# A change to a kernel

A Trainium2 kernel in raw Bass. Each change is traced through the code before it is run; then its result is given, and at the end why.

## The inputs

From the reference program:

~~~python
D_MODEL = 1024
BATCH = 1
SEQ = 256
DEPTH = 1
GRID_W = 64
CTX_LEN = 256
DN_HEADS = 8
DN_HEAD_DIM = 128
DN_WIDTH = DN_HEADS * DN_HEAD_DIM
SHORT_CONV = 5
CHUNK = 64
POOL_GROUPS = 4
POOL_WINDOWS = (2, 4, 8, 16)
POOL_WIDTH = D_MODEL
POOL_GROUP_DIM = POOL_WIDTH // POOL_GROUPS
D_MIX = DN_WIDTH + POOL_WIDTH
PROJ_SIZES = (3 * DN_WIDTH, 4 * DN_HEADS, DN_WIDTH, POOL_WIDTH, POOL_WIDTH)
D_PROJ = sum(PROJ_SIZES)
PROJ_SPLITS = tuple(int(s) for s in np.cumsum(PROJ_SIZES)[:-1])
EPS = 1e-6
DEPTH_2 = 2
N_MIXERS = 2
N_A = (DEPTH_2 + 1) // 2
N_B = DEPTH_2 // 2
N_MOD = 9
D_FF = 2816
CONV_DIM = D_MODEL
CONV_W = 3
MLA_HEADS = 8
QK_NOPE = 128
QK_ROPE = 64
QK_HEAD = QK_NOPE + QK_ROPE
V_HEAD = 128
Q_LORA = 256
KV_LORA = 128
ROPE_BASE = 10000.0
QK_SCALE = QK_HEAD ** -0.5
Q_BLOCK = 128
_drawn_inputs = setup_inputs
def setup_inputs(seed=0):
    out = dict(first_inputs(seed))
    for name, value in second_inputs(seed + 1).items():
        if name != "x":
            out[name + "_2"] = value
    return out
def setup_inputs(seed=0):
    import zlib
    import numpy as np
    out = dict(_drawn_inputs(seed))
    spreads = {}
    factors = {'b_mod': 4.547,
     'ctx_2': 4.112,
     'mla_g_qa_2': 8.0,
     'mla_g_kva_2': 6.451,
     'mla_g_q_2': 8.0,
     'mla_g_k_2': 8.0}
    for name, (base, spread) in spreads.items():
        noise = np.random.default_rng([zlib.crc32(name.encode()), seed]).standard_normal(out[name].shape)
        drawn = base * np.exp(spread * noise) if base else spread * noise
        out[name] = __import__('jax').numpy.asarray(drawn.astype(out[name].dtype))
    for name, factor in factors.items():
        out[name] = (out[name] * factor).astype(out[name].dtype)
    return out
~~~

## The kernel

This version passes the check below. Parts that the changes do not touch are left out, as marked.

~~~python
from contextlib import ExitStack
import numpy as np
import concourse.bass as bass
from concourse import mybir
F32 = mybir.dt.float32
F32R = mybir.dt.float32r
ACT = mybir.ActivationFunctionType
ALU = mybir.AluOpType
AX_X = mybir.AxisListType.X
P = 128
D = 1024
KT = D // P
L = 256
T = 2 * L
HEADS = 8
# ... lines 16 to 18 left out
EPS = 1e-6
CONV = 5
# ... lines 21 to 23 left out
NOPE, ROPE = 128, 64
QK_HEAD = NOPE + ROPE
TILES_PER_CHUNK = 8
CHUNK = TILES_PER_CHUNK * P
RING = 3
BANKS = 6
MOD_BANK, MISC_BANK = 6, 7
# ... lines 31 to 34 left out
N_FFN = 2 * (2 * HALF + HALF * KT // TILES_PER_CHUNK)
CH_FFN = [CH_OUT + N_OUT, 0, 0, 0]
# ... lines 37 to 40 left out
CH_MLA = CH_FFN[2] + N_FFN
# ... lines 42 to 48 left out
MOD_GROUPS = 11
MOD_TILES = MOD_COLS // P
# ... lines 51 to 59 left out
LATE_TURNS = {("ffn", 0): (0, 0, 2, None), ("sc", 0): (4, 4, 3, 7), ("ffn", 1): (5, 0, 7, 8), ("ffn", 2): (5, 4, 0, 9), ("mla", 0): (4, 4, 0, 10)}
def mod2(layer, vector):
    return 24 + 72 * layer + 8 * vector
class Cols:
# ... lines 64 to 68 left out
    CONV = 73
# ... lines 70 to 72 left out
    G_Q = 220
    G_K = 222
    A_LOG = 224
    DT_BIAS = 225
    BIAS = 226
    SEL = 226 + MOD_GROUPS * MOD_TILES + 24
    N = SEL + 7 + 32
class Const:
    IDENT, ONES = range(2)
    INCL = (2, 3)
    STRICT = (4, 5)
    LEVEL = (6, 13)
# ... lines 85 to 93 stand in the diff
           ("u", 3), ("z_dn", 1), ("z_dn", 2), ("u", 4), ("z_dn", 3), ("pool", 0), ("u", 5), ("z_dn", 4), ("z_dn", 5),
           ("u", 6), ("z_dn", 6), ("z_dn", 7), ("u", 7), ("z_pool", 4), ("z_pool", 5), ("z_pool", 6), ("z_pool", 7),
           ("pool", 1)]
# ... lines 97 to 106 left out
    before = [0] * (N_CHUNKS + 1)
# ... lines 108 to 143 left out
        for half in range(2):
            stage(("ffn", n, half), CH_FFN[n] + half * N_FFN // 2,
                  [Together(FFN_FIRST, 8)] + [8] * (2 * HALF - FFN_FIRST) + [HALF] * KT)
    before[N_CHUNKS] = count
    return before, stages, groups_before
CHUNK_BEFORE, GROUP_DONE, GROUPS_BEFORE = mark_plan()
def two_block_kernel(nc, stream, modstream, tokens, ctx2, conds, cols_in, consts_in, rope_tab, count_in, out):
    ctx = ExitStack()
    def sem(name):
        return ctx.enter_context(nc.semaphore(name))
    class Scope:
        def __enter__(self):
            self.stack = ExitStack()
            return self
        def __exit__(self, *_):
            self.stack.close()
        def __call__(self, name, shape, dt=F32):
            return self.stack.enter_context(nc.sbuf_tensor(name, shape, dt))
    def sb(name, shape, dt=F32):
        return ctx.enter_context(nc.sbuf_tensor(name, shape, dt))
    h = sb("h", [P, KT, T])
    w_raw = sb("w_raw", [P, RING, CHUNK])
    w_hi = sb("w_hi", [P, RING, CHUNK], F32R)
    w_lo = sb("w_lo", [P, RING, CHUNK], F32R)
    cols = sb("cols", [P, Cols.N])
    mods = sb("mods", [P, MOD_GROUPS * MOD_TILES, 2])
    consts = sb("consts", [P, Const.N, P])
    gains = sb("gains", [P, 7, KT, 2])
    gates = sb("gates", [P, 6, KT, 2])
    with Scope() as s:
        n_hi = s("n_hi", [P, KT, T], F32R)
        n_lo = s("n_lo", [P, KT, T], F32R)
    gdn_names = ["dec", "a", "at", "inner", "outer", "xt", "t1", "rhs", "vnew", "pt", "qdec", "ktok"]
    W = [{}, {}]
    with Scope() as s:
# ... lines 179 to 185 stand in the diff
                W[d][name] = W[d][room][:, 2 * at:2 * at + 2, :].rearrange("p a b -> p (a b)")\
                    .rearrange("p (j c) -> p j c", j=4)
# ... lines 188 to 192 left out
    with Scope() as s:
# ... lines 194 to 233 left out
    with Scope() as s:
        nt = s("nt", [P, 2, T])
        sq_acc = s("sq_acc", [P, T])
        rstd = s("rstd", [P, T])
# ... lines 238 to 244 left out
        with Scope() as s2:
            cq = s2("cq", [P, 2, L])
            ckv = s2("ckv", [P, T])
            kr = s2("kr", [P, T])
# ... lines 249 to 266 stand in the diff
    mod_full = [sem(f"mod_full{i}") for i in range(3)]
    recur_full = [sem(f"recur_full{i}") for i in range(RECUR_RING)]
# ... lines 269 to 277 left out
    w_lo_ready = sem("w_lo_ready")
    linear_done = sem("linear_done")
    groups_read = sem("groups_read")
    cond_ready = sem("cond_ready")
    mod_used = sem("mod_used")
# ... lines 283 to 289 stand in the diff
    rstd_ready = sem("rstd_ready")
    rstd_spread = sem("rstd_spread")
    scaled = sem("scaled")
# ... lines 293 to 300 left out
    def C(i, rows=P):
        return consts[0:rows, i, :]
    def col(i, n=1):
        return cols[:, i:i + n]
    BLK, PAIR = 32, 64
# ... lines 306 to 315 left out
    def step(ins):
        dve_count[0] += 1
        ins.then_inc(dve_step, 1)
        nc.vector.wait_ge(dve_step, dve_loop[0] + dve_count[0])
# ... lines 320 to 324 left out
    def mod_buffer(p):
        if p < MOD_EARLY:
            return mod_raw[:, p % 3, :], mod_full[p % 3], 16 * (p // 3 + 1)
        if p < MOD_LATE:
            n, slot = divmod(p - MOD_EARLY, RECUR_RING)
            room = mod_raw[:, slot, :] if slot < 3 else w_raw[:, slot - 3, :]
# ... lines 331 to 333 left out
    def load_mod(sp, p):
        g, k, half = mod_where(p)
        room, full, _ = mod_buffer(p)
        sp.dma_start(room, modstream[g * MOD_PARTS + 2 * k + half]).then_inc(full, 16)
# ... lines 338 to 341 left out
    def stream_loads(sp, first, last):
        while first < last and first % RING:
            sp.wait_ge(w_lo_ready, first - RING + 1)
# ... lines 345 to 402 left out
        at = CH_FFN[0] + RING
        for first, after, turn in ((CH_FFN[0], CH_SC, ("sc", 0)), (CH_SC, CH_FFN[1], ("ffn", 1)),
                                   (CH_FFN[1], CH_FFN[2], ("ffn", 2)), (CH_FFN[2], CH_MLA, ("mla", 0))):
# ... lines 406 to 439 left out
    def product3(pe, out_ap, tile, hi, lo, start, stop, before_low=None):
        slot, j = tile // TILES_PER_CHUNK % RING, tile % TILES_PER_CHUNK
        wh, wl = w_hi[:, slot, j * P:(j + 1) * P], w_lo[:, slot, j * P:(j + 1) * P]
        nc.tensor.matmul(out_ap, wl, hi, start=start, stop=False)
        nc.tensor.matmul(out_ap, wh, hi, start=False, stop=False)
        if before_low is not None:
            before_low()
        return nc.tensor.matmul(out_ap, wh, lo, start=False, stop=stop)
    def linear(pe, key, sizes, first_chunk, rhs, width, group0=0, chunk_off=0, group_off=0,
               before=None, after=None):
        tile = first_chunk * TILES_PER_CHUNK
        first = group0
# ... lines 452 to 472 left out
    def mod_part(pe, p):
        g, k, half = mod_where(p)
        room, full, count = mod_buffer(p)
# ... lines 476 to 503 left out
    def dve_mod_bias(dve, g, b=MISC_BANK):
        dve.wait_ge(mod_turned, g + 1)
        turned = bank[b][:].rearrange("p (b j c) -> p j b c", b=4, j=4)[:, :, :, 0:2]
        t0 = g * MOD_TILES
        bias = col(Cols.BIAS + t0, MOD_TILES).rearrange("p (j b) -> p j b", j=4)
# ... lines 509 to 514 left out
    NORMS = [(Cols.NORM_GAIN, M_SHIFT, M_SCALE)]
# ... lines 516 to 520 left out
    def dve_gain(dve, i):
        gain, _, scale = NORMS[i]
# ... lines 523 to 529 left out
        tiles = width // P
# ... lines 531 to 538 left out
        tiles = width // P
# ... lines 540 to 545 left out
    def dve_mean_square(dve, m, width):
        rows = norm_rows(width)
# ... lines 548 to 555 left out
    def dve_norm(dve, i, m, width, before=None):
# ... lines 557 to 585 left out
    def pe_norm(pe, key, m, width, name, summed=True):
# ... lines 587 to 596 left out
    def act_norm(act, i, m, width, copied=None):
# ... lines 598 to 602 left out
        for k in range(KT):
            act.wait_ge(scaled, KT * i + k + 1)
            for c, s_ in sides(width):
                last = nc.scalar.activation(n_hi[:, k, s_], nt[:, k % 2, s_], ACT.Identity,
                                            bias=mods[:, shift + k, c:c + 1])
# ... lines 608 to 624 left out
    def split_ahead(act, i, chunk_off=0, mark_off=0, turn_off=0):
        c = i + AHEAD
        act.wait_ge(raw_full[c % RING], 16 * (c // RING + 1) + turn_off)
        if i >= 1:
            act.wait_ge(linear_done, CHUNK_BEFORE[i] + mark_off)
        nc.scalar.copy(w_hi[:, c % RING, :], w_raw[:, c % RING, :]).then_inc(w_hi_ready, 1)
# ... lines 631 to 717 left out
        kind, hd = KQ_ITEMS[j]
        rows, first = (rk, 4 * hd) if kind == "k" else (rq, 2 * hd)
# ... lines 720 to 733 left out
        before = pe_operands(pe, 0)
# ... lines 735 to 1032 left out
    a_pair, a_xt, a_dist = (sem(f"a_{n}") for n in ("pair", "xt", "dist"))
# ... lines 1034 to 1038 left out
    for r_ in range(len(ROUNDS)):
# ... lines 1040 to 1054 left out
    def tok(t):
        return slice(t * P, (t + 1) * P)
# ... lines 1057 to 1064 left out
    def packed(b, rows=slice(0, P), width=PAIR, at=0):
        return bank[b][rows, at:at + 4 * width].rearrange("p (j c) -> p j c", j=4)
    def upper(b, rows=slice(0, P), width=PAIR):
        return packed(b, rows, width, at=L)
# ... lines 1069 to 1227 left out
                        last = nc.tensor.matmul(upper(b0 + 1, blk(dst), BLK)[:, j], w["at"][blk(src), j, blk(dst)],
                                                w["xc"][blk(src), j, in_half(src)], start=True, stop=True)
# ... lines 1230 to 1252 left out
                    last = nc.tensor.matmul(upper(b0 + 1, hi)[:, j], w["at"][lo, j, hi], w["xc"][lo, j],
                                            start=True, stop=True)
# ... lines 1255 to 1386 left out
        def values(r):
            for n, d, t, hs, b0, gc in per_batch(r):
                if r:
                    if ROUNDS[r - 1][0] < 3:
                        pool.wait_ge(g_st, n - 1)
                    else:
                        pool.wait_ge(g_vn, n - 1)
                tt(W[d]["rhs"][:], v_tok[:, t, hs], beta_of(t, gc), ALU.mult).then_inc(p_rhs, 1)
# ... lines 1395 to 1507 left out
            turned_groups(r, "first")
# ... lines 1509 to 1544 left out
            turned_groups(r, "half")
# ... lines 1546 to 1553 left out
            turned_groups(r, "last")
# ... lines 1555 to 1572 left out
        sem(n) for n in ("o_sq", "o_summed", "o_ms", "o_rs", "o_n", "y_hi_ready", "y_lo_ready"))
# ... lines 1574 to 1614 left out
        for hd in range(HEADS):
# ... lines 1616 to 1664 left out
    def dve_out(dve):
# ... lines 1666 to 1679 left out
        def out_low(i):
            dve.wait_ge(y_hi_ready, 5 + i)
            nc.vector.tensor_tensor(y_pair(y_lo, 4 + i), o_pairs[i], y_pair(y_hi, 4 + i).bitcast(F32),
                                    ALU.subtract).then_inc(y_lo_ready, 1)
# ... lines 1684 to 1698 left out
        for kt in range(KT):
# ... lines 1700 to 1727 left out
    def pe_ffn(pe, n):
        i, m, _, hid0 = FFNS[n]
        w, key, first = ffn_width(n), ("ffn", n, 0), CH_FFN[n]
        pe_norm(pe, key, m, w, ("ffn", n), summed=n > 0)
        turned = LATE_TURNS.get(("ffn", n), (None,))[-1]
        operands = pe_operands(pe, i)
# ... lines 1734 to 1750 left out
    def act_ffn(act, n):
        i, m, _, hid0 = FFNS[n]
        w, key = ffn_width(n), ("ffn", n, 0)
        g0 = GROUPS_BEFORE[key]
# ... lines 1755 to 1780 left out
        for c, s_ in sides(w):
# ... lines 1782 to 1787 left out
    def dve_ffn(dve, n):
        i, m, gate, hid0 = FFNS[n]
        w, key = ffn_width(n), ("ffn", n, 0)
        g0 = GROUPS_BEFORE[key]
# ... lines 1792 to 1794 left out
        dve_norm(dve, i, m, w, before=None if n else final_norm)
# ... lines 1796 to 1806 left out
        before = dve_count[0]
# ... lines 1808 to 1832 left out
        operands = pe_operands(pe, i)
# ... lines 1834 to 1845 left out
    def act_sc(act):
        i, m, _, hid0 = SC
        g0 = GROUPS_BEFORE["sc"]
        act_norm(act, i, m, T)
        def high(ct):
            act.wait_ge(groups_read, g0 + 3 * ct + 3)
            nc.scalar.copy(g_hi[:, ct, :], prod[:, ct % 2, :]).then_inc(hid_hi, 1)
        for j in range(N_SC):
            for g in finished(j, SC_FIRST):
# ... lines 1855 to 1857 left out
                act.wait_ge(linear_done, GROUP_DONE["sc"][g])
                if ct >= 2:
                    act.wait_ge(groups_read, g0 + 3 * ct - 4)
                nc.scalar.copy(silu[:, ct % 2, :], bank[(g0 + g) % BANKS][:]).then_inc(gate_ready, 1)
# ... lines 1862 to 1866 left out
    def dve_sc(dve):
        i, m, gate, hid0 = SC
        g0 = GROUPS_BEFORE["sc"]
# ... lines 1870 to 1879 left out
        for ct in range(KT):
            dve.wait_ge(gate_ready, hid0 + ct + 1)
            dve.wait_ge(linear_done, GROUP_DONE["sc"][3 * ct + 1])
            nc.vector.tensor_tensor(sc_pad[:, ct % 2, :, 1:1 + L],
                                    silu[:, ct % 2, :].rearrange("p (a t) -> p a t", a=2),
                                    bank[(g0 + 3 * ct + 1) % BANKS][:].rearrange("p (a t) -> p a t", a=2),
                                    ALU.mult).then_inc(groups_read, 2)
            dve.wait_ge(groups_read, g0 + 3 * ct + 2)
# ... lines 1888 to 1893 left out
            dve.wait_ge(linear_done, GROUP_DONE["sc"][3 * ct + 2])
            if ct >= 2:
                dve.wait_ge(hid_lo, hid0 + ct - 1)
            nc.vector.tensor_tensor(prod[:, ct % 2, :], sc_conv[:], bank[(g0 + 3 * ct + 2) % BANKS][:],
                                    ALU.mult).then_inc(groups_read, 1)
            if ct:
                low(ct - 1)
        low(KT - 1)
        for d in range(KT):
# ... lines 1903 to 1917 stand in the diff
    def mla_done(g):
        return GROUP_DONE["mla"][g]
    def pe_mla(pe):
        i, m, _, _ = MLA
        g0 = GROUPS_BEFORE["mla"]
# ... lines 1923 to 1925 left out
        linear(pe, "mla", [Together(MLA_FIRST, KT)], CH_MLA,
# ... lines 1927 to 1929 left out
        for j in range(2):
            last = nc.tensor.matmul(bank[MISC_BANK][:, 0:L], C(Const.ONES), a_sq[:, j, 0:L],
# ... lines 1932 to 1934 left out
        nc.tensor.matmul(bank[MOD_BANK][:], C(Const.ONES), a_sq[:, 2, :], start=True, stop=True)\
            .then_inc(l_summed, 1)
        def wait_lora(g, k):
# ... lines 1938 to 1945 stand in the diff
        pe.wait_ge(rope_t, 1)
        pe.wait_ge(l_ms, 1)
        nc.tensor.matmul(bank[MISC_BANK][:, 0:L], tab(Rope.PERM, P), kr[:, 0:L], start=True, stop=True)\
# ... lines 1949 to 2043 stand in the diff
               before=wait_out)
    def act_mla(act):
        i, m, _, _ = MLA
        g0 = GROUPS_BEFORE["mla"]
        act_norm(act, i, m, T, 10)
        act.dma_start(rope[:], rope_tab[:]).then_inc(rope_in_sem, 16)
        def read(g, dest, w):
            act.wait_ge(linear_done, mla_done(g))
            nc.scalar.copy(dest, bank[(g0 + g) % BANKS][:, 0:w]).then_inc(groups_read, 1)
# ... lines 2053 to 2056 left out
        def latent(n, w, parts):
            act.wait_ge(l_ms, n + 1)
            nc.scalar.activation(a_rstd[:, n, 0:w], a_rstd[:, n, 0:w], ACT.Sqrt).then_inc(l_rs, 1)
            for j in parts:
                act.wait_ge(l_scaled, j + 1)
                nc.scalar.copy(c_hi[:, j, 0:w], (cq[:, 0, :], cq[:, 1, :], ckv[:])[j]).then_inc(l_hi, 1)
        latent(0, L, (0, 1))
        for j in range(3):
            split_ahead(act, CH_MLA + 4 + j)
            for g in range(4 * j, 4 * j + 4):
                read(UQ + g, q_nope[:, g, :] if g < HEADS else q_raw[:, g - HEADS, :], L)
            if j == 0:
                latent(1, T, (2,))
        split_ahead(act, CH_MLA + 7)
# ... lines 2071 to 2104 stand in the diff
        g0 = GROUPS_BEFORE["mla"]
        dve_norm(dve, i, m, T)
# ... lines 2107 to 2113 stand in the diff
            dve.wait_ge(groups_read, g0 + j + 1)
            nc.vector.tensor_tensor(a_sq[:, j, 0:w], lat[j], lat[j], ALU.mult).then_inc(l_sq, 1)
        def latent_mean(j):
            w, n, b = ((L, 2 * P, MISC_BANK), (T, P, MOD_BANK))[j]
            dve.wait_ge(l_summed, j + 1)
            step(nc.vector.tensor_scalar(a_rstd[:, j, 0:w], bank[b][:, 0:w], 1.0 / n, EPS, ALU.mult, ALU.add))
            nc.vector.reciprocal(a_rstd[:, j, 0:w], a_rstd[:, j, 0:w]).then_inc(l_ms, 1)
        def latent_scale(n, w, parts):
            dve.wait_ge(l_rs, n + 1)
            for j in parts:
                nc.vector.scalar_tensor_tensor(lat[j], lat[j], col((Cols.G_QA, Cols.G_QA + 1, Cols.G_KVA)[j]),
                                               a_rstd[:, n, 0:w], ALU.mult, ALU.mult).then_inc(l_scaled, 1)
            for j in parts:
                dve.wait_ge(l_hi, j + 1)
                nc.vector.tensor_tensor(c_lo[:, j, 0:w], lat[j], c_hi[:, j, 0:w].bitcast(F32),
                                        ALU.subtract).then_inc(l_lo, 1)
# ... lines 2130 to 2133 left out
        dve.wait_ge(groups_read, g0 + 4)
        step(nc.vector.tensor_tensor(a_sq[:, 2, :], kr[:], kr[:], ALU.mult))
        nc.vector.tensor_scalar(kr[:], kr[:], col(Cols.G_K + 1), None, ALU.mult).then_inc(rope_t, 1)
        dve.wait_ge(rope_in_sem, 16)
        dve.wait_ge(rope_turned, 1)
        step(nc.vector.tensor_tensor(kr_rot[:, 0:L], bank[MISC_BANK][:, 0:L], tab(Rope.SIN), ALU.mult))
        step(nc.vector.tensor_tensor(rot[:, 0, :], kr[:, 0:L], tab(Rope.COS), ALU.mult))
# ... lines 2141 to 2157 stand in the diff
            dve.wait_ge(rope_turned, p + 2)
            nc.vector.tensor_tensor(turned, bank[MISC_BANK][:].rearrange("p (a t) -> p a t", a=2),
# ... lines 2160 to 2216 stand in the diff
    def store(sp):
        for d in range(KT):
            sp.wait_ge(groups_read, GROUPS_BEFORE[("ffn", 3, 1)] + 2 * HALF + d + 1)
# ... lines 2220 to 2274 left out
def lay_out(i):
# ... lines 2276 to 2283 left out
    first = np.concatenate([_tiles(ab), _tiles(wk)])
# ... lines 2285 to 2290 left out
        for half in range(2):
# ... lines 2292 to 2322 left out
    cols = np.zeros((P, Cols.N), f)
# ... lines 2324 to 2336 left out
    for at, g in ((Cols.G_Q, i["mla_g_q_2"][0]), (Cols.G_K, i["mla_g_k_2"][0])):
# ... lines 2338 to 2343 left out
    consts = np.zeros((P, Const.N, P), f)
# ... lines 2345 to 2347 left out
    for d in (FWD, BWD):
        lower = (c < r) if d == FWD else (c > r)
        consts[:, Const.STRICT[d]] = lower
        consts[:, Const.INCL[d]] = (r <= c) if d == FWD else (r >= c)
        for n, b in enumerate(LEVELS):
            consts[:, Const.LEVEL[d] + n] = lower & (r // (2 * b) == c // (2 * b)) & (r // b != c // b)
    n_freq = ROPE // 4
    inv = (f(10000.0) ** (-np.arange(n_freq, dtype=f) / n_freq)).astype(f)
    tok = np.arange(L)
    ang = np.stack([(tok // GRID_W).astype(f)[:, None] * inv, (tok % GRID_W).astype(f)[:, None] * inv], axis=1)
    ang = np.repeat(ang[:, :, None, :], 2, axis=2).reshape(L, ROPE).T
# ... lines 2359 to 2366 stand in the diff
    counts = np.zeros((P, 4, GRID_W), f)
    for n, w in enumerate(WINDOWS):
        counts[:, n] = 1.0 / (np.clip(gc - w // 2 + w, 0, GRID_W) - np.clip(gc - w // 2, 0, GRID_W))
    named = dict(stream=stream, modstream=modstream, tokens=tokens, ctx2=ctx2, conds=conds, cols=cols,
                 consts=consts, rope=rope, counts=counts)
# ... lines 2372 to 2382 left out
~~~

## The check

Each version is built for the chip and then run in the instruction-level simulator with its race detector on. The run must end, and the outputs must be finite and agree with the reference within bounds. A version can fail by a data race, a semaphore race, a deadlock, NaN or inf, wrong values, a read of memory that it has not written, or a refusal by the build. The simulator fills memory that was never written with NaN and refuses most reads of bytes that still belong to an earlier tile.

## Change 1, to the kernel above

~~~diff
--- before.py
+++ after.py
@@ -85,9 +85,7 @@
     N = 20
 class Rope:
     COS, SIN, PERM = 0, L, 2 * L
-    PAIR = PERM + P
-    SHARED = PAIR + 14
-    N = SHARED + HEADS
+    N = PERM + P
 LEVELS = (1, 2, 4, 8, 16, 32, 64)
 FWD, BWD = 0, 1
 IN_TAIL = [("u", 0), ("z_pool", 0), ("u", 1), ("z_pool", 1), ("z_pool", 2), ("u", 2), ("z_pool", 3), ("z_dn", 0),
@@ -179,7 +177,7 @@
         for d in (FWD, BWD):
             for name in gdn_names[:8]:
                 W[d][name] = s(f"gdn_{name}{d}", [P, 4, P])
-    sb("n_space", [P, 2, KT, T])
+    n_space = sb("n_space", [P, 2, KT, T])
     for d in (FWD, BWD):
         for room, names in (("inner", ("ac", "atc")), ("outer", ("xc", "xtc"))):
             for at, name in enumerate(names):
@@ -249,18 +247,20 @@
             kr_rot = s2("kr_rot", [P, T])
             a_sq = s2("a_sq", [P, 3, T])
             a_rstd = s2("a_rstd", [P, 2, T])
-            c_hi = s2("c_hi", [P, 3, T], F32R)
-            c_lo = s2("c_lo", [P, 3, T], F32R)
-            q_nope = s2("q_nope", [P, HEADS, L])
-            q_rope = s2("q_rope", [P, HEADS, L])
+            with Scope() as s3:
+                c_hi = s3("c_hi", [P, 3, T], F32R)
+                c_lo = s3("c_lo", [P, 3, T], F32R)
+            c_room = s2("c_room", [P, 6, T])
             k_nope = s2("k_nope", [P, HEADS, T])
-            k_rope = s2("k_rope", [P, HEADS // 2, T])
+            k_unit = s2("k_unit", [P, HEADS, T])
             v_att = s2("v_att", [P, 4, HEADS, P])
-            probs = s2("probs", [P, 2, T])
-            probs_t = s2("probs_t", [P, 4, L])
+            probs = s2("probs", [P, 4, T])
+            probs_t = s2("probs_t", [P, 2, 4, L])
             rot = s2("rot", [P, 2, L])
-            smax = s2("smax", [P, 2])
-            ssum = s2("ssum", [P, 2])
+            smax = s2("smax", [P, 2, 4])
+            ssum = s2("ssum", [P, 2, 4])
+            q_unit = s2("q_unit", [P, 2 * HEADS])
+            qk_gain = s2("qk_gain", [P, 1])
             rope = s2("rope", [P, Rope.N])
     bank = [ctx.enter_context(nc.psum_tensor(f"bank{b}", [P, 512], F32)) for b in range(8)]
     raw_full = [sem(f"raw_full{i}") for i in range(RING)]
@@ -283,7 +283,6 @@
     mod_copied = sem("mod_copied")
     mod_turned = sem("mod_turned")
     mod_ready = sem("mod_ready")
-    gains_ready = sem("gains_ready")
     sq_ready = sem("sq_ready")
     sum_ready = sem("sum_ready")
     ms_ready = sem("ms_ready")
@@ -1903,15 +1902,17 @@
             dve_residual(dve, "sc", 24, gate, T, d)
     l_sq, l_summed, l_ms, l_rs, l_scaled, l_hi, l_lo = (
         sem(f"lora_{n}") for n in ("sq", "summed", "ms", "rs", "scaled", "hi", "lo"))
-    h_sq, h_sq_used, h_summed, h_ms, h_rs, h_scaled = (
-        sem(f"head_{n}") for n in ("sq", "sq_used", "summed", "ms", "rs", "scaled"))
+    h_sq, h_summed, h_ms, h_rs, h_scaled, h_turned, h_bc, h_copied = (
+        sem(f"head_{n}") for n in ("sq", "summed", "ms", "rs", "scaled", "turned", "bc", "copied"))
     rope_t, rope_turned, rope_done = (sem(f"rope_{n}") for n in ("t", "turned", "done"))
-    s_ready, s_max, s_exp, s_norm, s_turned, s_copied, s_out, s_out_hi, s_out_lo = (
-        sem(f"att_{n}") for n in ("scores", "max", "exp", "norm", "turned", "copied", "out", "out_hi", "out_lo"))
-    h_bc = sem("head_bc")
-    q_raw = probs_t
+    s_ready, s_taken, s_max, s_exp, s_norm, s_turned, s_copied, s_out, s_out_hi, s_out_lo = (
+        sem(f"att_{n}") for n in ("scores", "taken", "max", "exp", "norm", "turned", "copied", "out", "out_hi", "out_lo"))
+    q_nope = n_space[:, 0, :, L:T]
+    q_raw = n_space[:, 1, 0:4, L:T]
     rope_sq = nt[:].rearrange("p a (b t) -> p (a b) t", b=2)
-    rk_rows, rq_rows = a_rstd[0:HEADS, 0, :], a_rstd[0:HEADS, 1, 0:L]
+    rq_rows, rk_rows = a_rstd[:, 0, 0:P], a_rstd[:, 1, 0:P]
+    prob_rooms = (probs[:], c_room[:, 0:4, :])
+    sq_rooms = (a_sq[:, 0, :], a_sq[:, 1, :], sq_acc[:], rstd[:], cq[:].rearrange("p a t -> p (a t)"), ckv[:])
     UQ, UK, UV, WO = 4, 16, 24, 32
     def tab(at, n=L):
         return rope[:, at:at + n]
@@ -1938,8 +1939,20 @@
             if g == UQ + 1 and k == 0:
                 pe.wait_ge(mod_ready, 11)
             pe.wait_ge(l_lo, k + 1)
+        def sum_queries(j):
+            pe.wait_ge(h_sq, j + 1)
+            for x in range(4):
+                qt, e = divmod(x, 2)
+                last = nc.tensor.matmul(bank[MOD_BANK][32 * x:32 * x + 32, 0:P], col(Cols.SEL + 7 - j, 32),
+                                        sq_rooms[j][:, e * L + qt * P:e * L + (qt + 1) * P],
+                                        start=(j == 0), stop=False)
+            last.then_inc(h_summed, 1)
         def wait_kv(g, k):
-            pe.wait_ge(l_lo, 3)
+            if g == UK:
+                pe.wait_ge(l_lo, 3)
+                pe.wait_ge(l_ms, 2)
+            if g >= UK + 4:
+                sum_queries(g - UK - 4)
         linear(pe, "mla", [2] * 12, CH_MLA + 4, lambda g, k: (c_hi[:, k, 0:L], c_lo[:, k, 0:L]), L, group0=UQ,
                before=wait_lora)
         pe.wait_ge(rope_in_sem, 16)
@@ -1949,95 +1962,115 @@
             .then_inc(rope_turned, 1)
         linear(pe, "mla", [1] * 8, CH_MLA + 7, lambda g, k: (c_hi[:, 2, :], c_lo[:, 2, :]), T, group0=UK,
                before=wait_kv)
-        pe.wait_ge(l_ms, 2)
-        for j in range(4):
-            pe.wait_ge(h_sq, j + 1)
-            for e in range(2):
-                hd = 2 * j + e
-                last = nc.tensor.matmul(bank[MOD_BANK][0:HEADS, 0:L], col(Cols.SEL + 7 - hd, HEADS),
-                                        a_sq[:, j % 2, e * L:(e + 1) * L], start=(hd == 0), stop=False)
-            last.then_inc(h_summed, 1)
         pe.wait_ge(h_sq, 5)
         for j in range(4):
-            last = nc.tensor.matmul(bank[MOD_BANK][0:HEADS, 0:L], tab(Rope.PAIR + 6 - 2 * j, HEADS), rope_sq[:, j, :],
-                                    start=False, stop=(j == 3))
+            for x in range(4):
+                qt, e = divmod(x, 2)
+                half_ = slice(e * ROPE, (e + 1) * ROPE)
+                last = nc.tensor.matmul(bank[MOD_BANK][32 * x:32 * x + 32, 0:P],
+                                        cols[half_, Cols.SEL + 7 - j:Cols.SEL + 7 - j + 32],
+                                        rope_sq[half_, j, tok(qt)], start=False, stop=(j == 3))
         last.then_inc(h_summed, 1)
-        pe.wait_ge(rope_t, 2)
-        for p in range(2):
+        def turn_queries(p):
+            pe.wait_ge(rope_t, 2)
             pe.wait_ge(rope_done, p + 1)
             nc.tensor.matmul(bank[MISC_BANK][:], tab(Rope.PERM, P), q_raw[:, 2 * p:2 * p + 2, :],
                              start=True, stop=True).then_inc(rope_turned, 1)
-        chunk = CH_MLA + 8
-        pe.wait_ge(w_lo_ready, chunk + 1)
-        for vi in range(8):
-            g, half, t = g0 + UV + vi, vi // 4, vi % 4
-            pe.wait_ge(groups_read, g - BANKS + 1)
-            out_ap = bank[g % BANKS][:]
-            c_h, c_l = c_hi[:, 2, tok(t)], c_lo[:, 2, tok(t)]
-            w_h, w_l = (w[:, chunk % RING, half * 512:(half + 1) * 512] for w in (w_hi, w_lo))
-            nc.tensor.matmul(out_ap, c_h, w_l, start=True, stop=False)
-            nc.tensor.matmul(out_ap, c_l, w_h, start=False, stop=False)
-            nc.tensor.matmul(out_ap, c_h, w_h, start=False, stop=True).then_inc(linear_done, 1)
-        pe.wait_ge(rope_done, 3)
-        for hd in range(HEADS):
+        def values(first, n):
+            chunk = CH_MLA + 8
+            if first == 0:
+                pe.wait_ge(w_lo_ready, chunk + 1)
+            for vi in range(first, first + n):
+                g, half, t = g0 + UV + vi, vi // 4, vi % 4
+                pe.wait_ge(groups_read, g - BANKS + 1)
+                out_ap = bank[g % BANKS][:]
+                c_h, c_l = c_hi[:, 2, tok(t)], c_lo[:, 2, tok(t)]
+                w_h, w_l = (w[:, chunk % RING, half * 512:(half + 1) * 512] for w in (w_hi, w_lo))
+                nc.tensor.matmul(out_ap, c_h, w_l, start=True, stop=False)
+                nc.tensor.matmul(out_ap, c_l, w_h, start=False, stop=False)
+                nc.tensor.matmul(out_ap, c_h, w_h, start=False, stop=True).then_inc(linear_done, 1)
+        def sum_keys(hd):
             pe.wait_ge(h_sq, 6 + hd)
-            last = nc.tensor.matmul(bank[MISC_BANK][0:HEADS, :], col(Cols.SEL + 7 - hd, HEADS), a_sq[:, hd % 2, :],
-                                    start=(hd == 0), stop=False)
+            if hd == 0:
+                pe.wait_ge(rope_done, 3)
+            for t in range(4):
+                last = nc.tensor.matmul(bank[MISC_BANK][32 * t:32 * t + 32, 0:P], col(Cols.SEL + 7 - hd, 32),
+                                        sq_rooms[(4 + hd) % 6][:, tok(t)], start=(hd == 0), stop=False)
             if hd < HEADS - 1:
                 last.then_inc(h_summed, 1)
-        nc.tensor.matmul(bank[MISC_BANK][0:HEADS, :], tab(Rope.SHARED, HEADS), a_sq[:, 2, :],
-                         start=False, stop=True).then_inc(h_summed, 1)
-        def scores(hd):
+                return
+            for t in range(4):
+                last = nc.tensor.matmul(bank[MISC_BANK][32 * t:32 * t + 32, 0:P], consts[0:ROPE, Const.ONES, 0:32],
+                                        a_sq[0:ROPE, 2, tok(t)], start=False, stop=True)
+            last.then_inc(h_summed, 1)
+        turn_queries(0)
+        values(0, 2)
+        turn_queries(1)
+        pe.wait_ge(h_ms, 1)
+        nc.tensor.transpose(bank[MOD_BANK][:, 0:P], rq_rows, C(Const.IDENT)).then_inc(h_turned, 1)
+        values(2, 2)
+        for hd in range(HEADS):
+            sum_keys(hd)
+            if hd < 4:
+                values(4 + hd, 1)
+        def spread_keys(first):
+            for s_ in range(4):
+                for t in range(4):
+                    hd = first + (t + s_) % 4
+                    rows = slice(32 * t, 32 * t + 32)
+                    last = nc.tensor.matmul(bank[4 + hd % 4][:, tok(t)],
+                                            consts[rows, Const.IDENT, 32 * t + hd:32 * t + hd + 1].to_broadcast([32, P]),
+                                            rk_rows[rows, :], start=True, stop=True)
+            last.then_inc(h_bc, 1)
+        def scores(p):
             for qt in range(2):
-                b = bank[2 * (hd % 2) + qt]
+                for e in range(2):
+                    if p:
+                        pe.wait_ge(s_taken, 4 * (p - 1) + 2 * qt + e + 1)
+                    nc.tensor.matmul(bank[2 * qt + e][:], q_nope[:, 2 * p + e, tok(qt)], k_nope[:, 2 * p + e, :],
+                                     start=True, stop=False)
+                for e in range(2):
+                    half_ = slice(e * ROPE, (e + 1) * ROPE)
+                    nc.tensor.matmul(bank[2 * qt + e][:], q_raw[half_, p, tok(qt)], kr_rot[half_, :],
+                                     start=False, stop=True).then_inc(s_ready, 1)
+        pe.wait_ge(groups_read, g0 + WO)
+        pe.wait_ge(h_scaled, 3)
+        scores(0)
+        pe.wait_ge(h_rs, 2)
+        spread_keys(0)
+        pe.wait_ge(h_copied, 4)
+        spread_keys(4)
+        for p in range(HEADS // 2):
+            if p + 1 < HEADS // 2:
+                scores(p + 1)
+            if p == 0:
+                pe.wait_ge(h_copied, HEADS)
+            for e in range(2):
+                for pair in range(2):
+                    if p or e:
+                        pe.wait_ge(s_copied, 2 * (2 * p + e - 1) + pair + 1)
+                    for kt in range(2):
+                        for qt in range(2):
+                            if pair == 0 and kt == 0:
+                                pe.wait_ge(s_norm, 4 * p + 2 * qt + e + 1)
+                            last = nc.tensor.transpose(bank[4 + pair][:, kt * L + qt * P:kt * L + (qt + 1) * P],
+                                                       prob_rooms[p % 2][:, 2 * qt + e, tok(2 * pair + kt)],
+                                                       C(Const.IDENT))
+                    last.then_inc(s_turned, 1)
+            for e in range(2):
+                hd = 2 * p + e
                 if hd >= 2:
-                    pe.wait_ge(s_exp, 2 * (hd - 2) + qt + 1)
-                nc.tensor.matmul(b[:], q_nope[:, hd, tok(qt)], k_nope[:, hd, :], start=True, stop=False)
-                nc.tensor.matmul(b[:], q_rope[:, hd, tok(qt)], k_rope[:, hd // 2, :], start=False,
-                                 stop=True).then_inc(s_ready, 1)
-        pe.wait_ge(groups_read, g0 + WO)
-        pe.wait_ge(h_rs, 1)
-        for j in range(4):
-            for e in range(2):
-                hd = 2 * j + e
-                last = nc.tensor.matmul(bank[j][:, e * L:(e + 1) * L],
-                                        C(Const.IDENT, HEADS)[:, hd:hd + 1].to_broadcast([HEADS, P]),
-                                        rq_rows, start=True, stop=True)
-            last.then_inc(h_bc, 1)
-        pe.wait_ge(h_rs, 2)
-        for hd in range(HEADS):
-            if hd >= 4:
-                pe.wait_ge(h_scaled, 4 + hd - 3)
-            nc.tensor.matmul(bank[4 + hd % 4][:], C(Const.IDENT, HEADS)[:, hd:hd + 1].to_broadcast([HEADS, P]),
-                             rk_rows, start=True, stop=True).then_inc(h_bc, 1)
-            if hd == 5:
-                scores(0)
-        pe.wait_ge(h_scaled, 12)
-        for hd in range(HEADS):
-            if hd + 1 < HEADS:
-                scores(hd + 1)
-            for pair in range(2):
-                if hd:
-                    pe.wait_ge(s_copied, 2 * (hd - 1) + pair + 1)
-                for e in range(2):
-                    for qt in range(2):
-                        if pair == 0 and e == 0:
-                            pe.wait_ge(s_norm, 2 * hd + qt + 1)
-                        last = nc.tensor.transpose(bank[4 + pair][:, e * L + qt * P:e * L + (qt + 1) * P],
-                                                   probs[:, qt, tok(2 * pair + e)], C(Const.IDENT))
-                last.then_inc(s_turned, 1)
-            if hd >= 2:
-                pe.wait_ge(s_out_lo, hd - 1)
-            for t in range(4):
-                if t % 2 == 0:
-                    pe.wait_ge(s_copied, 2 * hd + t // 2 + 1)
-                last = nc.tensor.matmul(bank[6 + hd % 2][:, 0:L], v_att[:, t, hd, :], probs_t[:, t, :],
-                                        start=(t == 0), stop=(t == 3))
-            last.then_inc(s_out, 1)
+                    pe.wait_ge(s_out_lo, hd - 1)
+                for t in range(4):
+                    if t % 2 == 0:
+                        pe.wait_ge(s_copied, 2 * hd + t // 2 + 1)
+                    last = nc.tensor.matmul(bank[6 + e][:, 0:L], v_att[:, t, hd, :], probs_t[:, e, t, :],
+                                            start=(t == 0), stop=(t == 3))
+                last.then_inc(s_out, 1)
         def wait_out(g, k):
             if g == WO:
                 if k == 0:
-                    pe.wait_ge(s_exp, 2 * HEADS)
+                    pe.wait_ge(s_taken, 2 * HEADS)
                     pe.wait_ge(s_copied, 2 * HEADS)
                 pe.wait_ge(s_out_lo, k + 1)
         linear(pe, "mla", [KT] * KT, CH_MLA + 9, lambda g, k: (n_hi[:, k, 0:L], n_lo[:, k, 0:L]), L, group0=WO,
@@ -2071,34 +2104,47 @@
         for g in range(8):
             read(UK + g, k_nope[:, g, :], T)
         split_ahead(act, CH_MLA + 8)
-        for vi in range(8):
-            read(UV + vi, v_att[:, vi % 4, 4 * (vi // 4):4 * (vi // 4) + 4, :].rearrange("p a d -> p (a d)"), T)
-        for j, rows in enumerate((rq_rows, rk_rows)):
-            act.wait_ge(h_ms, j + 1)
-            nc.scalar.activation(rows, rows, ACT.Sqrt).then_inc(h_rs, 1)
-        scale = float(QK_HEAD) ** -0.5
-        def softmax(hd):
-            act.wait_ge(s_max, hd + 1)
-            for qt in range(2):
-                if hd:
-                    act.wait_ge(s_turned, 2 * hd)
-                nc.scalar.activation(probs[:, qt, :], bank[2 * (hd % 2) + qt][:], ACT.Exp, scale=scale,
-                                     bias=smax[:, qt:qt + 1], accum_out=ssum[:, qt:qt + 1]).then_inc(s_exp, 1)
-        def out_high(hd):
-            act.wait_ge(s_out, hd + 1)
-            nc.scalar.copy(n_hi[:, hd, 0:L], bank[6 + hd % 2][:, 0:L]).then_inc(s_out_hi, 1)
-        for hd in range(HEADS):
-            softmax(hd)
-            if hd:
-                out_high(hd - 1)
-            act.wait_ge(s_turned, 2 * hd + 1)
-            if hd:
-                act.wait_ge(s_out, hd)
-            nc.scalar.copy(probs_t[:, 0:2, :].rearrange("p a t -> p (a t)"), bank[4][:]).then_inc(s_copied, 1)
-            act.wait_ge(s_turned, 2 * hd + 2)
-            nc.scalar.copy(probs_t[:, 2:4, :].rearrange("p a t -> p (a t)"), bank[5][:]).then_inc(s_copied, 1)
-        out_high(HEADS - 1)
-        for j in range(9):
+        def read_values(first, n):
+            for vi in range(first, first + n):
+                read(UV + vi, v_att[:, vi % 4, 4 * (vi // 4):4 * (vi // 4) + 4, :].rearrange("p a d -> p (a d)"), T)
+        read_values(0, 4)
+        act.wait_ge(h_turned, 1)
+        turned = bank[MOD_BANK][:, 0:P].rearrange("p (x j) -> p j x", x=4)[:, 0:4, :]
+        nc.scalar.activation(q_unit[:].rearrange("p (j x) -> p j x", x=4), turned, ACT.Sqrt).then_inc(h_rs, 1)
+        read_values(4, 4)
+        act.wait_ge(h_ms, 2)
+        nc.scalar.activation(rk_rows, rk_rows, ACT.Sqrt).then_inc(h_rs, 1)
+        def copy_units(first, n):
+            for hd in range(first, first + n):
+                act.wait_ge(h_bc, hd // 4 + 1)
+                nc.scalar.copy(k_unit[:, hd, :], bank[4 + hd % 4][:]).then_inc(h_copied, 1)
+        def softmax(p):
+            for x in range(4):
+                act.wait_ge(s_max, 2 * p + x // 2 + 1)
+                room = prob_rooms[p % 2][:, x, :]
+                nc.scalar.activation(room, room, ACT.Exp, scale=q_unit[:, 4 * p + x:4 * p + x + 1],
+                                     bias=smax[:, p % 2, x:x + 1],
+                                     accum_out=ssum[:, p % 2, x:x + 1]).then_inc(s_exp, 1)
+        copy_units(0, 6)
+        softmax(0)
+        copy_units(6, 2)
+        for p in range(HEADS // 2):
+            for e in range(2):
+                hd = 2 * p + e
+                if hd >= 2:
+                    act.wait_ge(s_out, hd - 1)
+                for pair in range(2):
+                    act.wait_ge(s_turned, 2 * hd + pair + 1)
+                    nc.scalar.copy(probs_t[:, e, 2 * pair:2 * pair + 2, :].rearrange("p a t -> p (a t)"),
+                                   bank[4 + pair][:]).then_inc(s_copied, 1)
+            if p + 1 < HEADS // 2:
+                softmax(p + 1)
+            for e in range(2):
+                act.wait_ge(s_out, 2 * p + e + 1)
+                nc.scalar.copy(n_hi[:, 2 * p + e, 0:L], bank[6 + e][:, 0:L]).then_inc(s_out_hi, 1)
+            if p == 1:
+                split_ahead(act, CH_MLA + 9)
+        for j in range(1, 9):
             split_ahead(act, CH_MLA + 9 + j)
     def dve_mla(dve):
         i, m, gate, _ = MLA
@@ -2107,7 +2153,6 @@
         dve_mod_bias(dve, 10, turn_bank("mla"))
         dve.wait_ge(mod_ready, 11)
         step(dve_gate(dve, 5))
-        step(nc.vector.memset(q_rope[:], 0.0))
         lat = (cq[:, 0, :], cq[:, 1, :], ckv[:])
         for j in range(3):
             w = (L, L, T)[j]
@@ -2141,17 +2186,18 @@
         step(nc.vector.tensor_tensor(kr_rot[:, 0:L], kr_rot[:, 0:L], rot[:, 0, :], ALU.add))
         nc.vector.tensor_copy(kr_rot[:, L:T], kr[:, L:T]).then_inc(rope_done, 1)
         dve.wait_ge(rope_done, 1)
+        nc.vector.tensor_tensor(qk_gain[:], col(Cols.G_Q), col(Cols.G_K), ALU.mult)
         for j in range(4):
             dve.wait_ge(groups_read, g0 + UQ + 2 * j + 2)
-            if j >= 2:
-                dve.wait_ge(h_summed, j - 1)
             qn = q_nope[:, 2 * j:2 * j + 2, :]
-            nc.vector.tensor_tensor(a_sq[:, j % 2, :].rearrange("p (a t) -> p a t", a=2), qn, qn,
-                                    ALU.mult).then_inc(h_sq, 1)
+            nc.vector.tensor_tensor(sq_rooms[j].rearrange("p (a t) -> p a t", a=2), qn, qn, ALU.mult).then_inc(h_sq, 1)
         dve.wait_ge(groups_read, g0 + UK)
-        nc.vector.tensor_tensor(rope_sq, q_raw[:], q_raw[:], ALU.mult).then_inc(h_sq, 1)
+        nc.vector.tensor_tensor(rope_sq, q_raw, q_raw, ALU.mult).then_inc(h_sq, 1)
         dve.wait_ge(h_sq, 5)
-        nc.vector.tensor_scalar(q_raw[:], q_raw[:], col(Cols.G_Q + 1), None, ALU.mult).then_inc(rope_t, 1)
+        nc.vector.tensor_scalar(q_raw, q_raw, col(Cols.G_Q + 1), None, ALU.mult).then_inc(rope_t, 1)
+        nc.vector.tensor_scalar(q_nope, q_nope, qk_gain[:], None, ALU.mult).then_inc(h_scaled, 1)
+        dve.wait_ge(h_summed, 5)
+        nc.vector.tensor_scalar(rq_rows, bank[MOD_BANK][:, 0:P], QK_HEAD * EPS, None, ALU.add).then_inc(h_ms, 1)
         for p in range(2):
             part = q_raw[:, 2 * p:2 * p + 2, :]
             turned = probs[:, p, :].rearrange("p (a t) -> p a t", a=2)
@@ -2160,57 +2206,55 @@
                                     tab(Rope.SIN).unsqueeze(1).to_broadcast([P, 2, L]), ALU.mult).then_inc(rope_done, 1)
             step(nc.vector.tensor_tensor(part, part, tab(Rope.COS).unsqueeze(1).to_broadcast([P, 2, L]), ALU.mult))
             dve.wait_ge(rope_done, p + 2)
-            step(nc.vector.tensor_tensor(part, part, turned, ALU.add))
-        def head_mean(rows, b, w, summed):
-            dve.wait_ge(h_summed, summed)
-            step(nc.vector.tensor_scalar(rows, bank[b][0:HEADS, 0:w], 1.0 / QK_HEAD, EPS, ALU.mult, ALU.add))
-            nc.vector.reciprocal(rows, rows).then_inc(h_ms, 1)
-        head_mean(rq_rows, MOD_BANK, L, 5)
+            nc.vector.tensor_tensor(part, part, turned, ALU.add).then_inc(h_scaled, 1)
         for hd in range(HEADS):
             dve.wait_ge(groups_read, g0 + UK + hd + 1)
             if hd >= 2:
-                dve.wait_ge(h_summed, 5 + hd - 1)
-            nc.vector.tensor_tensor(a_sq[:, hd % 2, :], k_nope[:, hd, :], k_nope[:, hd, :], ALU.mult).then_inc(h_sq, 1)
-        head_mean(rk_rows, MISC_BANK, T, 13)
-        for j in range(4):
-            dve.wait_ge(h_bc, j + 1)
-            qn, r_ = q_nope[:, 2 * j:2 * j + 2, :], bank[j]
-            nc.vector.scalar_tensor_tensor(qn, qn, col(Cols.G_Q), r_[:].rearrange("p (a t) -> p a t", a=2),
-                                           ALU.mult, ALU.mult)
-            for e in range(2):
-                s_ = slice(e * ROPE, (e + 1) * ROPE)
-                last = nc.vector.tensor_tensor(q_rope[s_, 2 * j + e, :], q_raw[s_, j, :],
-                                               r_[s_, e * L:(e + 1) * L], ALU.mult)
-            last.then_inc(h_scaled, 1)
-        for hd in range(HEADS):
-            dve.wait_ge(h_bc, 4 + hd + 1)
-            kn, r_ = k_nope[:, hd, :], bank[4 + hd % 4]
-            nc.vector.scalar_tensor_tensor(kn, kn, col(Cols.G_K), r_[:], ALU.mult, ALU.mult)
-            s_ = slice(hd % 2 * ROPE, (hd % 2 + 1) * ROPE)
-            nc.vector.tensor_tensor(k_rope[s_, hd // 2, :], kr_rot[s_, :], r_[s_, :], ALU.mult).then_inc(h_scaled, 1)
-        scale = float(QK_HEAD) ** -0.5
-        def find_max(hd):
-            if hd:
-                dve.wait_ge(s_exp, 2 * hd)
+                dve.wait_ge(h_summed, (1, 2, 3, 4, 6, 7)[hd - 2])
+            nc.vector.tensor_tensor(sq_rooms[(4 + hd) % 6], k_nope[:, hd, :], k_nope[:, hd, :], ALU.mult)\
+                .then_inc(h_sq, 1)
+        dve.wait_ge(h_rs, 1)
+        step(nc.vector.reciprocal(q_unit[:], q_unit[:]))
+        dve.wait_ge(h_summed, 13)
+        step(nc.vector.tensor_scalar(rk_rows, bank[MISC_BANK][:, 0:P], 1.0 / QK_HEAD, EPS, ALU.mult, ALU.add))
+        nc.vector.reciprocal(rk_rows, rk_rows).then_inc(h_ms, 1)
+        def find_max(p):
+            room = prob_rooms[p % 2]
             for qt in range(2):
-                dve.wait_ge(s_ready, 2 * hd + qt + 1)
-                step(nc.vector.tensor_reduce(smax[:, qt:qt + 1], bank[2 * (hd % 2) + qt][:], AX_X, ALU.max))
-            nc.vector.tensor_scalar(smax[:], smax[:], -scale, None, ALU.mult).then_inc(s_max, 1)
-        def normalise(hd):
-            dve.wait_ge(s_exp, 2 * hd + 2)
-            step(nc.vector.reciprocal(ssum[:], ssum[:]))
+                for e in range(2):
+                    x, hd = 2 * qt + e, 2 * p + e
+                    dve.wait_ge(s_ready, 4 * p + x + 1)
+                    if qt == 0:
+                        dve.wait_ge(h_copied, hd + 1)
+                        if p >= 2:
+                            dve.wait_ge(s_turned, 2 * (hd - 4) + 2)
+                    nc.vector.tensor_tensor(room[:, x, :], bank[x][:], k_unit[:, hd, :], ALU.mult).then_inc(s_taken, 1)
+                dve.wait_ge(s_taken, 4 * p + 2 * qt + 2)
+                step(nc.vector.tensor_reduce(smax[:, p % 2, 2 * qt:2 * qt + 2], room[:, 2 * qt:2 * qt + 2, :], AX_X,
+                                             ALU.max))
+                m_ = smax[:, p % 2, 2 * qt:2 * qt + 2]
+                nc.vector.scalar_tensor_tensor(m_, m_, -1.0, q_unit[:, 4 * p + 2 * qt:4 * p + 2 * qt + 2],
+                                               ALU.mult, ALU.mult).then_inc(s_max, 1)
+        def normalise(p):
             for qt in range(2):
-                nc.vector.tensor_scalar(probs[:, qt, :], probs[:, qt, :], ssum[:, qt:qt + 1], None,
-                                        ALU.mult).then_inc(s_norm, 1)
+                dve.wait_ge(s_exp, 4 * p + 2 * qt + 2)
+                total = ssum[:, p % 2, 2 * qt:2 * qt + 2]
+                step(nc.vector.reciprocal(total, total))
+                for e in range(2):
+                    x = 2 * qt + e
+                    room = prob_rooms[p % 2][:, x, :]
+                    nc.vector.tensor_scalar(room, room, ssum[:, p % 2, x:x + 1], None, ALU.mult).then_inc(s_norm, 1)
         def out_low(hd):
             dve.wait_ge(s_out_hi, hd + 1)
             nc.vector.tensor_tensor(n_lo[:, hd, 0:L], bank[6 + hd % 2][:, 0:L], n_hi[:, hd, 0:L].bitcast(F32),
                                     ALU.subtract).then_inc(s_out_lo, 1)
-        for hd in range(HEADS):
-            find_max(hd)
-            normalise(hd)
-            if hd:
-                out_low(hd - 1)
+        for p in range(HEADS // 2):
+            find_max(p)
+            normalise(p)
+            if p:
+                out_low(2 * p - 2)
+                out_low(2 * p - 1)
+        out_low(HEADS - 2)
         out_low(HEADS - 1)
         for d in range(KT):
             dve_residual(dve, "mla", WO, gate, L, d)
@@ -2359,8 +2403,6 @@
     ang = np.concatenate([ang, ang])
     rope = np.zeros((P, Rope.N), f)
     rope[:, Rope.COS:Rope.COS + L], rope[:, Rope.SIN:Rope.SIN + L] = np.cos(ang), np.sin(ang)
-    rope[:ROPE, Rope.PAIR + 6] = rope[ROPE:, Rope.PAIR + 7] = 1
-    rope[:ROPE, Rope.SHARED:Rope.SHARED + HEADS] = 1
     partner = np.where(c % 32 < 16, c + 16, c - 16)
     rope[:, Rope.PERM:Rope.PERM + P] = np.where(r == partner, np.where(c % 32 < 16, -1.0, 1.0), 0.0)
     gc = np.arange(GRID_W)
~~~

### Trace

1. Hunks in order:
- Rope loses PAIR and SHARED.
- n_space gets a name.
- c_hi/c_lo go into a closed scope, with c_room [P,6,T] after it. k_unit, q_unit and qk_gain are new; probs, probs_t, smax and ssum grow; q_rope and k_rope go.
- gains_ready goes.
- The head_* and att_* semaphores change. q_nope and q_raw become views of n_space, and sq_rooms and prob_rooms are named.
- PE: query sums move inside the UK groups; values split up; keys summed per quadrant; spread_keys; scores and outputs per head pair.
- ACT and DVE: matching rewrites.
- Host: PAIR and SHARED rows dropped.

2. Space. Removed: q_nope 8192, q_rope 8192, k_rope 8192 bytes. Added: k_unit 16384, probs +4096, probs_t +4096. These cancel. The small tensors add 48+64+4 and rope drops 88, net +28 bytes before padding. The total cannot be formed. c_hi plus c_lo is 12288 bytes, exactly c_room.

3. Do q_nope and q_raw overwrite live n_hi/n_lo? They sit at columns L:T of n_space. ACT writes them through `read(UQ + g, ...)` after linear_done for a UQ group. Matmuls finish in program order, so the MLA down-projections that read n_hi/n_lo at width T are over. Later `nc.scalar.copy(n_hi[:, 2 * p + e, 0:L]` uses 0:L only, which is disjoint.

4. Query sums. At g=UK, `pe.wait_ge(l_ms, 2)` frees MOD_BANK from the latent mean. At UK+4..UK+7, j=0..3 wait h_sq 1..4. DVE squares wait on groups_read through UQ+8 and on rope_turned 1, which PE issues before UK, so these close no cycle. Slice SEL+7-j, 32 wide, fits N=SEL+39 and puts the one at row 32x+j. The four x cover all 128 rows, each with its own start=True quadrant; the Trainium skill's PSUM page makes the zero region bank × written quadrants, so these do not clear one another.

5. Rope squares add K=64 matmuls: e=0 uses rows 0-63 into quadrants 0 and 2, e=1 rows 64-127 into 1 and 3. Could two row tiles collide? A quadrant always sees the same e, so no bank × quadrant is shared across row tiles here. h_summed reaches 5.

6. qk_gain is written without a step. Its reader follows `dve.wait_ge(h_sq, 5)`, incremented by later DVE instructions; ScalarE/VectorE queues are strict FIFO, so the write has finished. Two columns, [P,1], legal pointer scalar.

7. rq_rows reads all of MOD_BANK 0:P after h_summed 5 and adds 192·EPS; sqrt then reciprocal yields rstd/sqrt(192), so the old scale is included. PE transposes it after h_ms 1, into columns DVE has finished with. ACT reads column 32x+j into q_unit 4j+x, and softmax uses 4p+x with x=2qt+e: agreed. ACT reaches this after read_values(0,4), whose values(2,2) PE issues after the transpose; the transpose needs only h_ms 1, so nothing circles.

8. Turning queries. turn_queries(0) needs rope_t 2 and rope_done 1. DVE's p=0 waits rope_turned 2 and gives rope_done 2, which turn_queries(1) awaits; rope_done 3 frees MISC for sum_keys(0). The final adds raise h_scaled to 3, which PE awaits before scores.

9. Key squares use rooms 4,5,0,1,2,3,4,5. Room 0 waits h_summed 1, up to room 3 at 4; the second use of room 4 waits 6 (key 0) and of room 5 waits 7 (key 1). Each matches its last PE reader. cq and ckv had their last ACT read before l_hi 3, awaited by DVE. sum_keys gives 6..12, and hd=7 gives 13 after adding `a_sq[0:ROPE, 2, tok(t)]`, one copy of the duplicated 64 rope rows. rk_rows then has 128 finite rows; an unused row gives sqrt(1/EPS)=1000.

10. spread_keys. For s_=0, t=0..3 go to hd 0,1,2,3, banks 4..7; s_=1 goes to 5,6,7,4; the last trip to 7,4,5,6. Could different row tiles meet in a bank? Neighbouring instructions always use different banks; the return to one bank is three instructions later (t=1 at s_=0, then t=0 at s_=1, bank 5). Matmuls issue in order and row tile 0 must finish its own s_=0 first, but the skill gives an issue offset of about 4 ns between tiles, so the margin is thin. This remains a small doubt. Banks 6 and 7 are free: `pe.wait_ge(h_rs, 2)` follows both the ACT read and the DVE read. The second call waits h_copied 4.

11. Scores. Bank x=2qt+e; the half-row matmuls of e=0 and e=1 use different banks. groups_read g0+WO frees banks 0-3. scores(p) waits s_taken 4(p-1)+x+1, exactly the DVE product's count; s_ready comes out as 4p+x+1, as find_max expects.

12. find_max. p=0: x=0 waits h_copied 1, x=1 waits 2; ACT's copy_units(0,6) precedes softmax(0). p=2: room 0 is reused, and hd=4 waits s_turned 2, hd=5 waits 4, the last transposes of heads 0 and 1. p=1 writes c_room over c_hi and c_lo[0]; PE's last reads there are values, before scores in program order. smax[p%2] was last read by softmax(p-2), and normalise(p-2) waited s_exp for it. s_max counts 2p+qt+1, as ACT waits.

13. The loop. p=0: PE waits h_copied 8; ACT copies units 6 and 7 after softmax(0), which needs only find_max(0). Transposes wait s_norm 4p+2qt+e+1, the DVE order. ACT copies, runs softmax(1), then out-high for 0,1. p=1: DVE runs find_max(1), normalise(1), out_low(0),(1); PE hd=2 waits s_out_lo 1. scores(2) waits s_taken at most 8, from find_max(1), so no cycle. p=3: out_low(4),(5), then (6),(7); PE hd=6 waits s_out_lo 5. probs_t room e waits s_out hd-1 for its previous head.

14. Tail. wait_out asks s_taken 16 and s_copied 16, the totals, freeing banks 0-5. split_ahead(CH_MLA+9) moves to p=1; its linear_done mark is groups before chunk 9, all values, already done. The rest run j=1..8. Uses of gains_ready in omitted lines cannot be seen.

15. Arithmetic: (q·gq·gk)·k plus rotated rope terms, times k_unit by column, with q_unit as the Exp scale and -max·q_unit as bias. This equals the old logits. q_unit is positive, so the max survives.

16. Weighing. No count, bank or alias failed. The riskiest new access is find_max writing c_room over c_hi/c_lo, closed by `dve.wait_ge(s_ready, 4 * p + x + 1)`, behind PE's value matmuls. The residual doubt is row-tile spacing in spread_keys. The forecast is a pass.

Verdict before the run: it passes the check (chance of passing: 79 in 100).

### Result

The version failed with a data race.

~~~text
PsumBankConflict: PSUM bank conflict (core 0): PE WRITE(bank5) and the earlier PE WRITE(bank5) both use PSUM bank 5, partitions 0-31, and nothing orders them: the earlier instruction is PE instruction #10047 and engine PE is only synchronized with PE instructions through #10037. PSUM collision: two Tensor Engine matmuls from different row tiles (stationary operands at SBUF partitions 32 and 0, tiling mode 32x128) write the same PSUM bank quadrant (partitions 0-127 and 0-127) without ordering. The PE array runs different row tiles of one tiling mode concurrently; on trn2 this is NRT error 1004 (PSUM_COLLISION) at 4 or more fp32 columns per matmul and silently wrong sums at 1-2 columns.
Prior Instruction I-10754 :  PE Matmult out=[dt.float32@bank5_set+128:[[512, 128], [1, 128]]] in=[dt.float32@a_rstd_set+33280:[[1024, 32], [1, 128]], dt.float32@consts_set+81953:[[2560, 32], [0, 128]]] start_tensor_calc=True stop_tensor_calc=True tile_size=(32, 128) tile_position=(32, 0) 
Current Instruction I-10757 :  PE Matmult out=[dt.float32@bank5_set:[[512, 128], [1, 128]]] in=[dt.float32@a_rstd_set+512:[[1024, 32], [1, 128]], dt.float32@consts_set+1:[[2560, 32], [0, 128]]] start_tensor_calc=True stop_tensor_calc=True tile_size=(32, 128) tile_position=(0, 0) 
~~~

## Trying a fix

Step 10 named this pair: I-10754 (t=1, tile position 32) and I-10757 (t=0), both hd=1, bank 5; PE #10047 is the earlier one, synchronized only through #10037. Spacing is no ordering. A repair needs one row tile per bank; full-height selection supplies it without waits.

~~~diff
--- before.py
+++ after.py
@@ -2018,8 +2018,7 @@
                 for t in range(4):
                     hd = first + (t + s_) % 4
-                    rows = slice(32 * t, 32 * t + 32)
                     last = nc.tensor.matmul(bank[4 + hd % 4][:, tok(t)],
-                                            consts[rows, Const.IDENT, 32 * t + hd:32 * t + hd + 1].to_broadcast([32, P]),
-                                            rk_rows[rows, :], start=True, stop=True)
+                                            C(Const.IDENT)[:, 32 * t + hd:32 * t + hd + 1].to_broadcast([P, P]),
+                                            rk_rows, start=True, stop=True)
             last.then_inc(h_bc, 1)
         def scores(p):
~~~

Every spread matmul now uses all 128 rows, so no two row tiles meet in banks 4 to 7. The identity column still picks row 32t+hd; the other rows are multiplied by zero and `sum_keys` has written all of them with finite values. Counts and space stay as they were. The rope squares and score halves keep one row tile per bank quadrant. The remaining risk is a fault in the softmax loop that this stop hid. Chance of passing: 85 in 100.

The patched version passed the check.

The run confirms that the full-height selection clears the race check and that no later fault shows; it was not run on a chip. The patch cures the fault: all these matmuls use one row tile. It gives up the concurrency of the four row tiles in `spread_keys`. "A repair needs one row tile per bank" is too strong: a wait between the row tiles would also order them.

## Why change 1 failed

The deciding rule is in the PSUM page of the Trainium skill and in the message: matmuls from different row tiles of one tiling mode may not write one bank and quadrant at once, disjoint columns included, and software must order them. Before the change `C(Const.IDENT, HEADS)` kept each spread in one row tile.

A chip would likely be harmed, since 128 columns exceed the four that give error 1004; that the two overlap in time is likely, not run.

The trace in hindsight. Step 10 went wrong. It visited the right lines, asked the right question and reached the pair in bank 5. It then called a distance of three instructions "a small doubt" and the verdict was a pass.

It also leaned on "row tile 0 must finish its own s_=0 first", which orders row tile 0 only against itself. Row tile 1's earlier write is not covered. Row tile 1's write starts about 4 ns after row tile 0's and streams as many columns (128 columns take at least 53 ns, even at 2.4 GHz, by the TensorE page), so it can still be writing when row tile 0 begins again.

The nearest waits, `pe.wait_ge(h_rs, 2)` and `pe.wait_ge(h_copied, 4)`, stand outside the loops, so nothing separates the pair. Step 5 had applied the proper test, bank × quadrant across row tiles, and step 10 had the facts to do so as well. Step 16 carries the error on: "No count, bank or alias failed" is false for banks 4 to 7, and the riskiest new access was in `spread_keys`, not in `find_max`.

Step 9 has a harmless slip. The stationary operand `consts[0:ROPE, Const.ONES, 0:32]` adds the shared rope sum to all 32 rows of each quadrant, so an unused row of `rk_rows` does not come to sqrt(1/EPS)=1000. It is still finite. In the patched version the identity column runs over all 128 rows and weights every row but the chosen one by zero, so that finiteness carries the repair.

To carry over. Where short-contraction matmuls start at different SBUF partitions, list the row tiles of one tiling mode that write each PSUM bank and quadrant; unless a wait for the earlier write or an explicit drain separates them, give each row tile its own bank or quadrant or use one row tile throughout, and do not count issue distance or disjoint columns as order.
